# A change to a kernel

A Trainium2 kernel in raw Bass. Each change is traced through the code before it is run; then its result is given, and at the end why.

## The inputs

From the reference program:

~~~python
D_MODEL = 1024
BATCH = 1
SEQ = 128
DEPTH = 1
DEC_BATCH = 1
DEC_SEQ = 2048
PAST_LEN = 128
GRID_W = 64
D_HYENA = 512
D_RET = 512
N_RET_HEADS = 4
RET_HEAD_DIM = D_RET // N_RET_HEADS
RET_CHUNK = 128
SHORT_CONV = 3
FILTER_EMB = 33
FILTER_HIDDEN = 64
N_EXPERTS = 16
EC_CAPACITY_FACTOR = 2
D_EXPERT = 1024
ROPE_BASE = 10000.0
EPS = 1e-6
IN_COLS = 3 * D_HYENA + 4 * D_RET + 2 * D_MODEL
kernel_name = "hybrid_hyena_retention_ec_dit_step"
F32 = jnp.float32
~~~

The reference program's inputs, by name, type and shape:

~~~text
x_prompt: float32 [1, 128, 1024]
x_sample: float32 [1, 2048, 1024]
state_ret_fwd: float32 [1, 1, 4, 128, 128]
state_ret_bwd: float32 [1, 1, 4, 128, 128]
c: float32 [1, 1024]
c_ctx: float32 [1024]
w_mod: float32 [1, 1024, 6144]
b_mod: float32 [1, 6144]
norm1_g: float32 [1, 1024]
w_in: float32 [1, 1024, 5632]
hy_conv_w: float32 [1, 3, 1536]
hy_conv_b: float32 [1, 1536]
hy_f_w1: float32 [1, 33, 64]
hy_f_b1: float32 [1, 64]
hy_f_freq: float32 [1, 64]
hy_f_w2: float32 [1, 64, 64]
hy_f_b2: float32 [1, 64]
hy_f_w3: float32 [1, 64, 1024]
hy_decay: float32 [1, 1024]
hy_bias: float32 [1, 512]
ret_decay_fwd: float32 [1, 4]
ret_decay_bwd: float32 [1, 4]
ret_gn_g: float32 [1, 512]
w_hy_o: float32 [1, 512, 1024]
w_ret_o: float32 [1, 512, 1024]
w_out: float32 [1, 1024, 1024]
norm2_g: float32 [1, 1024]
w_router: float32 [1, 1024, 16]
w_e_gate: float32 [1, 16, 1024, 1024]
w_e_up: float32 [1, 16, 1024, 1024]
w_e_down: float32 [1, 16, 1024, 1024]
norm_f_g: float32 [1024]
~~~

## The kernel

This version passes the check below. Parts that the changes do not touch are left out, as marked.

~~~python
import numpy as np
import concourse.bass as bass
from concourse import mybir
from contextlib import ExitStack
F32 = mybir.dt.float32
I32 = mybir.dt.int32
BF16 = mybir.dt.bfloat16
F32R = mybir.dt.float32r
ALU = mybir.AluOpType
ACT = mybir.ActivationFunctionType
AX = mybir.AxisListType
P = 128
DM = 1024
KT = DM // P
LAT, CTX = 2048, 128
NLAT = LAT // P
NT = NLAT + 1
# ... lines 18 to 20 left out
HEADS, HD = 4, 128
NE, CAP, CCAP = 16, 2 * LAT // 16, 2 * CTX // 16
# ... lines 23 to 29 left out
        self.sem = sem
        self.steps, self.k, self.next = list(steps), len(steps), 0
        assert len(set(self.steps)) == self.k
    def give(self, eng):
        eng.sem_inc(self.sem, 2 * self.k)
    def at(self, rnd, step):
        return (rnd + 2) * self.k + self.steps.index(step) + 1
    def inc(self, step):
        assert self.steps[self.next % self.k] == step, (self.steps[self.next % self.k], step)
        self.next += 1
        return self.sem, 1
# ... lines 41 to 55 left out
    sb = lambda n, sh, dt=F32: ctx.enter_context(nc.sbuf_tensor(f"{phase}_{n}", sh, dt))
    pb = lambda n, sh: ctx.enter_context(nc.psum_tensor(f"{phase}_{n}", sh, F32))
# ... lines 58 to 61 left out
HAD = 16
def had(sp, *sems):
    for each in sems:
        for sem in each if isinstance(each, list) else [each]:
            sp.sem_inc(sem, HAD)
def retire(sp, s):
    for sem in s["last"]:
        sp.sem_clear(sem)
def take(v, k):
    return bass.ds(v, k)
# ... lines 72 to 149 left out
def phase_filters(nc, d, s):
# ... lines 151 to 156 left out
    with ExitStack() as ctx:
        sb, pb, sem, counted = makers(nc, ctx, s, "filters")
# ... lines 159 to 185 left out
        bank = pb("bank1", [P, 8, 512])
# ... lines 187 to 193 left out
        AL = counted("act_layer", ["a0", "a1", "a2", "a3", "a4", "s0", "a5", "s1", "a6", "s2", "a7", "s3", "a8", "s4",
# ... lines 195 to 197 left out
        PR, AR, GR = counted("pe_mod_row", ["row"]), counted("act_mod_row", ["row"]), counted("pool_mod_row", ["row"])
# ... lines 199 to 242 left out
                sp.wait_ge(GR.sem, GR.at(CH - 1, "row"))
# ... lines 244 to 270 left out
                    pe.wait_ge(AR.sem, AR.at(t - 1, "row"))
# ... lines 272 to 322 left out
                        pe.wait_ge(GR.sem, GR.at(3, "row"))
                        pe.wait_ge(AR.sem, AR.at(4, "row"))
# ... lines 325 to 368 left out
                    act.wait_ge(PR.sem, PR.at(t - 2, "row"))
                    act.activation(parts[:, t % 2, :], pm, ACT.Copy).then_inc(*AM.inc("parts"))
                def mod_row(t):
                    act.wait_ge(PR.sem, PR.at(t, "row"))
# ... lines 373 to 474 left out
                    g.wait_ge(AR.sem, AR.at(t, "row"))
                    g.tensor_tensor(mrow[:, cut], mrow[:, cut], bmod[:, cut], ALU.add).then_inc(*GR.inc("row"))
def layout(x):
# ... lines 478 to 505 left out
    gate, up = (x[n][0].reshape(NE, KT, P, KT, P).transpose(0, 3, 2, 1, 4).reshape(NE, KT, P, DM)
# ... lines 507 to 511 left out
    sb = lambda n, sh, dt=F32: ctx.enter_context(nc.sbuf_tensor(n, sh, dt))
    return {
        "own": [], "last": [], "stack": ExitStack(), "last_stack": ExitStack(),
        "ident": sb("ident", [P, P]),
# ... lines 516 to 541 left out
    act.activation(y, a, ACT.Exp, scale=-1.0).then_inc(done_a, 1)
    act.wait_ge(done_v, 2)
    act.activation(r, w, ACT.Ln).then_inc(done_a, 1)
def phase_tokens(nc, d, s):
    with ExitStack() as ctx:
        sb, pb, sem, counted = makers(nc, ctx, s, "tokens")
# ... lines 548 to 550 left out
        ssq = sb("ssq", [P, 2])
        rstd = sb("rstd", [P, 2])
        eps = sb("eps", [P, 1])
        xn = sb("xn", [P, DM])
        hT = sb("hT", [P, KT, P])
# ... lines 556 to 575 left out
        tp = pb("tp", [P, KT * P])
# ... lines 577 to 597 left out
        VB = counted("dve_back", ["qc", "qs1", "qs2", "q", "kc", "ks1", "ks2", "k",
                                         "s0", "s1", "s2", "s3"])
        GB = counted("pool_back", ["vzf", "vzb", "gs"])
        LOOP = NLAT - 2
        with nc.Block() as block:
# ... lines 603 to 668 left out
            def _(pe):
                PF.give(pe)
                PB.give(pe)
                def front(t, h):
                    pe.wait_ge(AF.sem, AF.at(t, "xn"))
                    pe.wait_ge(AF.sem, AF.at(t - 1, "h3"))
                    pe.wait_ge(VF.sem, VF.at(t - 1, "h7"))
                    for k in range(KT):
                        mm = pe.transpose(tp[:, P * k:P * k + P], xn[:, P * k:P * k + P], s["ident"][:])
                    mm.then_inc(*PF.inc("xT"))
# ... lines 679 to 721 left out
            def _(act):
# ... lines 723 to 731 left out
                def front(t, h, cond, k):
# ... lines 733 to 739 left out
                    act.wait_ge(VF.sem, VF.at(t, "rstd"))
# ... lines 741 to 744 left out
                    for m in range(KT // 2):
                        act.activation(hT[:, m, :], tp[:, P * m:P * m + P], ACT.Identity,
                                       bias=s["shift1"][:, m, cond:cond + 1], scale=s["scale1"][:, m, cond:cond + 1])\
# ... lines 748 to 782 left out
            def _(v):
# ... lines 784 to 789 left out
                def front(t, h, cond, k):
                    v.wait_ge(PF.sem, PF.at(t, "xT"))
                    v.wait_ge(hst, 16 * t + HAD)
                    v.wait_ge(AF.sem, AF.at(t - 1, "high"))
                    for m in range(KT // 2, KT):
                        v.tensor_scalar(hT[:, m, :], tp[:, P * m:P * m + P], s["scale1"][:, m, cond:cond + 1],
                                        s["shift1"][:, m, cond:cond + 1], ALU.mult, ALU.add).then_inc(*VF.inc(f"h{m}"))
                    v.wait_ge(AF.sem, AF.at(t, "high"))
                    v.wait_ge(VF.sem, VF.at(t, "h7"))
                    v.wait_ge(PB.sem, PB.at(t - 2, "g"))
                    v.tensor_tensor(hl[:, h].rearrange("p a b -> p (a b)"), hT[:].rearrange("p a b -> p (a b)"),
                                    hh[:, h].rearrange("p a b -> p (a b)").bitcast(F32), ALU.subtract)\
                     .then_inc(*VF.inc("low"))
                def norm(t, h):
                    v.wait_ge(AF.sem, AF.at(t, "sqrt"))
                    v.reciprocal(rstd[:, h:h + 1], rstd[:, h:h + 1]).then_inc(*VF.inc("rstd"))
                def turn(t, h, k, n, name):
                    v.wait_ge(PB.sem, PB.at(t, name))
                    if n == 0:
                        v.wait_ge(rld[h], 16 * (k + 1))
                    v.wait_ge(PB.sem, PB.at(t - 1, "kvb" if n else "qkT"))
                    v.wait_ge(VB.sem, VB.at(t, "q") if n else VB.at(t - 1, "k"))
                    heads = lambda a: a.rearrange("p (e c) -> p e c", e=HEADS)
                    v.tensor_tensor(heads(cosm[:]), heads(pq[n][:]),
                                    rope[:, h, 2 * n, :].unsqueeze(1).broadcast_to([P, HEADS, P]), ALU.mult)\
                     .then_inc(*VB.inc(name + "c"))
                    part = lambda a: a.rearrange("p (e g u c) -> p e g u c", e=HEADS, g=2, u=2)
                    sin = rope[:, h, 2 * n + 1, :].rearrange("p (g u c) -> p g u c", g=2, u=2)
                    for u in range(2):
                        v.tensor_tensor(part(sinm[:])[:, :, :, u, :], part(pq[n][:])[:, :, :, 1 - u, :],
                                        sin[:, :, u, :].unsqueeze(1).broadcast_to([P, HEADS, 2, 32]), ALU.mult)\
                         .then_inc(*VB.inc(f"{name}s{u + 1}"))
                    v.wait_ge(VB.sem, VB.at(t, name + "s2"))
                    v.tensor_tensor(qk[:, n, :], cosm[:], sinm[:], ALU.add).then_inc(*VB.inc(name))
# ... lines 824 to 859 left out
            def _(g):
# ... lines 861 to 863 left out
                def back(t, h, k):
                    g.wait_ge(AB.sem, AB.at(t, "v"))
                    g.wait_ge(PB.sem, PB.at(t - 1, "kvb"))
                    for n, name in enumerate(("vzf", "vzb")):
                        g.tensor_tensor(vz[:, n, :].rearrange("p (e c) -> p e c", e=HEADS),
                                        vs[:, h, :].rearrange("p (e c) -> p e c", e=HEADS),
                                        zeta[:, 4 * n:4 * n + 4].unsqueeze(2).broadcast_to([P, HEADS, P]), ALU.mult)\
                         .then_inc(*GB.inc(name))
                    g.wait_ge(AB.sem, AB.at(t, "silu"))
                    g.tensor_tensor(gs[:, h, :], gs[:, h, :], gn[:], ALU.mult).then_inc(*GB.inc("gs"))
# ... lines 874 to 882 left out
def phase_hyena_in(nc, d, s):
    GR = N2 // 4
    NB = len(COLUMNS)
    with ExitStack() as ctx:
        sb, pb, sem, counted = makers(nc, ctx, s, "hyin")
# ... lines 888 to 924 left out
        AZ = counted("act_z", sum([zs[m] + [f"c{m}"] for m in range(3)], []))
# ... lines 926 to 934 left out
        with nc.Block() as block:
# ... lines 936 to 975 left out
            def _(pe):
# ... lines 977 to 979 left out
                def turn(i, g):
                    if g < 2:
                        pe.wait_ge(VT.sem, VT.at(i - 1, f"T{GR - 1}" if g else "TC"))
                    else:
                        pe.wait_ge(VT.sem, VT.at(i, f"T{g - 2}"))
                    if g == 0:
                        pe.wait_ge(VC.sem, VC.at(i, "u"))
                    if g == GR:
                        pe.transpose(pt[:, 0, 0:P], u[:, LAT:TOK], s["ident"][:]).then_inc(*PT.inc("TC"))
                        return
                    for q in range(2):
                        at = K1 * (4 * g + 2 * q)
                        mm = pe.transpose(pt[:, g % 2, P * q:P * q + P], u[:, at:at + P], s["ident"][:])
                    mm.then_inc(*PT.inc(f"T{g}"))
# ... lines 994 to 1004 left out
                for i in range(CB):
                    for m in range(3):
                        slot = (3 * i + m) % 2
# ... lines 1008 to 1027 left out
            def _(act):
# ... lines 1029 to 1031 left out
                def split(i, m):
                    slot = (3 * i + m) % 2
# ... lines 1034 to 1058 left out
                for i in range(CB):
                    for m in range(3):
# ... lines 1061 to 1077 left out
                        act.activation(c[:, m % 2, 1:ZW - 1], z[:, 1:ZW - 1], ACT.Identity,
                                       bias=conv[:, i:i + 1, m, 3], scale=conv[:, i:i + 1, m, 1]).then_inc(*AZ.inc(f"c{m}"))
# ... lines 1080 to 1083 left out
            def _(v):
# ... lines 1085 to 1087 left out
                def split(i, m):
                    slot = (3 * i + m) % 2
# ... lines 1090 to 1093 left out
                def turned(i, g):
                    if g == GR:
                        v.wait_ge(PT.sem, PT.at(i, "TC"))
                        v.wait_ge(cst, 16 * i + HAD)
                        v.tensor_copy(uc[:], pt[:, 0, 0:P]).then_inc(*VT.inc("TC"))
                        return
                    v.wait_ge(PT.sem, PT.at(i, f"T{g}"))
                    v.wait_ge(PS.sem, PS.at(i, f"S{g - 2}") if g >= 2 else PS.at(i - 1, f"S{g + GR - 2}"))
                    v.tensor_copy(ut[:, g % 2, :], pt[:, g % 2, 0:256]).then_inc(*VT.inc(f"T{g}"))
# ... lines 1103 to 1144 left out
def phase_middle(nc, d, s):
# ... lines 1146 to 1151 left out
    with ExitStack() as ctx:
        sb, pb, sem, counted = makers(nc, ctx, s, "middle")
# ... lines 1154 to 1169 left out
        pr = sb("pr", [P, 4, 512])
# ... lines 1171 to 1187 left out
        rstd = sb("rstd5", [P, 2, HEADS])
# ... lines 1189 to 1192 left out
        bank = pb("bank4", [P, 8, 512])
        pk, pu, pq = bank[:, 0:2, :], bank[:, 2:4, :], bank[:, 4, :]
        pS, pO, pY = bank[:, 5, :], bank[:, 6, :], bank[:, 7, :]
        py, pcr, pcy = bank[:, 0:4, :], bank[:, 0:2, :], bank[:, 4, :]
# ... lines 1197 to 1215 left out
        VB = counted("dve_norm", [f"st{e}" for e in range(HEADS)] + ["spare"] + [f"mv{e}" for e in range(HEADS)] +
                   ["rstd"] + [f"n{e}" for e in range(HEADS)] + ["y"])
# ... lines 1218 to 1223 left out
        with nc.Block() as block:
# ... lines 1225 to 1302 left out
            def _(pe):
                for steps in (PS, PB, PF, PO, PY, PH):
                    steps.give(pe)
                def front(t):
                    m = t % SL
                    pe.wait_ge(ldp[m], 48 * (t // SL + 1))
                    for b in range(2):
                        rows = slice(64 * b, 64 * b + 64)
                        pe.wait_ge(AS.sem, AS.at(t - 1, f"k{b}"))
                        mm = pe.matmul(pk[:, b, :], tg[rows, m, P:2 * P], ks[rows, m, :], start=True, stop=True)
                    mm.then_inc(*PS.inc("k"))
                    for b in range(2):
                        rows = slice(64 * b, 64 * b + 64)
                        pe.wait_ge(VS.sem, VS.at(t - 1, f"a{b}"))
                        mm = pe.matmul(pu[:, b, :], tg[rows, m, 0:P], us[rows, m, :], start=True, stop=True)
                    mm.then_inc(*PS.inc("u"))
                def back(t):
                    m = t % SL
                    pe.wait_ge(VS.sem, VS.at(t, "a1"))
                    pe.wait_ge(AB.sem, AB.at(t - 1, "q"))
                    for b in range(2):
                        rows = slice(64 * b, 64 * b + 64)
                        mm = pe.matmul(pq[rows, :], tg[:, m, 256 + 64 * b:320 + 64 * b], a[:, t % 2, b, :],
                                       start=True, stop=True)
                    mm.then_inc(*PB.inc("q"))
# ... lines 1328 to 1354 left out
                def turn(r):
                    pe.wait_ge(VB.sem, VB.at(r, "y"))
                    pe.wait_ge(AY.sem, AY.at(r - 1, "yT"))
                    for e in range(HEADS):
                        cut = slice(P * e, P * e + P)
                        mm = pe.transpose(pY[:, cut], y[:, r % 2, cut], s["ident"][:])
                    mm.then_inc(*PY.inc("yT"))
# ... lines 1362 to 1407 left out
            def _(act):
                for steps in (AS, AB, AD, AY):
                    steps.give(act)
                def front(t):
                    act.wait_ge(PS.sem, PS.at(t, "k"))
                    for b in range(2):
                        act.wait_ge(VS.sem, VS.at(t - 2, f"a{b}"))
                        act.activation(kk[:, t % 2, b, :], pk[:, b, :], ACT.Copy).then_inc(*AS.inc(f"k{b}"))
                def back(t):
                    act.wait_ge(stp[t % 2], 16 * (t // 2) + HAD)
                    act.wait_ge(PB.sem, PB.at(t, "q"))
                    act.activation(q[:, t % 2, :], pq[:], ACT.Copy).then_inc(*AB.inc("q"))
# ... lines 1420 to 1423 left out
                def std(r):
                    act.wait_ge(VB.sem, VB.at(r, "mv3"))
                    act.activation(rstd[:, r % 2, :], mv[:, r % 2, :, 1], ACT.Sqrt, bias=eps[:]).then_inc(*AD.inc("std"))
                def copy(r):
                    h = r % 2
                    act.wait_ge(PY.sem, PY.at(r, "yT"))
                    act.wait_ge(st[h], 16 * (r // 2) + HAD)
                    act.activation(yT[:, h].rearrange("p a b -> p (a b)"), pY[:], ACT.Copy).then_inc(*AY.inc("yT"))
                    act.wait_ge(AY.sem, AY.at(r, "yT"))
                    act.dma_start(d["yret"][:, :, take(chunk(r) * P, P)], yT[:, h]).then_inc(st[h], 16)
                front(0)
                act.wait_ge(ldc, 32)
                act.activation(dec[:], lg[:], ACT.Exp, scale=float(P)).then_inc(cs, 1)
                for n in range(2):
                    for e in range(HEADS):
                        act.activation(xi[:, n, e, :], dist[:, 2 + n, :], ACT.Exp,
                                       scale=lg[:, 4 * n + e:4 * n + e + 1]).then_inc(cs, 1)
                act.wait_ge(cv, 8)
                act.activation(mask[:], mask[:], ACT.Exp).then_inc(ca, 1)
# ... lines 1443 to 1456 left out
            def _(v):
# ... lines 1458 to 1480 left out
                def norm(r):
                    m, h = r % SL, r % 2
                    v.wait_ge(AD.sem, AD.at(r, "std"))
                    v.reciprocal(rstd[:, h, :], rstd[:, h, :]).then_inc(*VB.inc("rstd"))
                    v.wait_ge(VB.sem, VB.at(r, "rstd"))
                    v.wait_ge(PY.sem, PY.at(r - 2, "yT"))
                    for e in range(HEADS):
                        cut = slice(P * e, P * e + P)
                        v.tensor_scalar(on[:, h, cut], pO[:, cut], mv[:, h, e, 0:1], rstd[:, h, e:e + 1],
                                        ALU.subtract, ALU.mult).then_inc(*VB.inc(f"n{e}"))
                    v.wait_ge(VB.sem, VB.at(r, "n3"))
                    v.tensor_tensor(y[:, h, :], on[:, h, :], gs[:, m, :], ALU.mult).then_inc(*VB.inc("y"))
                def hyena(i, groups):
# ... lines 1494 to 1496 left out
                    v.wait_ge(sty[h], 16 * (i // 2) + HAD)
# ... lines 1498 to 1507 left out
                for e in range(HEADS):
                    v.scalar_tensor_tensor(mask[:, e, :], dist[:, 1, :], lg[:, 4 + e:5 + e], mask[:, e, :],
                                           ALU.mult, ALU.add).then_inc(cv, 1)
                v.wait_ge(ca, 1)
                v.tensor_tensor(mask[:], mask[:], s["ident"][:].unsqueeze(1).broadcast_to([P, HEADS, P]), ALU.add)\
# ... lines 1513 to 1516 left out
                for r in range(ROUNDS):
# ... lines 1518 to 1526 left out
                    if r == DONE + 1:
                        v.wait_ge(cpe, 1)
                        for n, (x, k) in enumerate(((0, 0), (1, 1), (0, 1), (1, 0))):
                            v.tensor_tensor(pr[:, n, :], pcr[:, x, :], kc[:, k, :], ALU.mult).then_inc(cdv, 1)
                        v.wait_ge(cdv, 4)
                        v.tensor_tensor(pr[:, 0, :], pr[:, 0, :], pr[:, 1, :], ALU.subtract).then_inc(cdv, 1)
                        v.wait_ge(cdv, 5)
                        v.tensor_tensor(pr[:, 1, :], pr[:, 2, :], pr[:, 3, :], ALU.add).then_inc(cdv, 1)
# ... lines 1535 to 1548 left out
            def _(g):
# ... lines 1550 to 1553 left out
                def front(r):
                    m, h = r % SL, r % 2
                    g.wait_ge(ld[m], 80 * (r // SL) + (48 if r == NLAT else 80))
                    g.wait_ge(PO.sem, PO.at(r - 2, "o"))
                    for n, name in enumerate(("qf", "qb")):
                        g.tensor_tensor(qx[:, h, n, :], qkT[:, m, 0, :], xi[:, n].rearrange("p e c -> p (e c)"),
                                        ALU.mult).then_inc(*GF.inc(name))
# ... lines 1561 to 1575 left out
def phase_merge(nc, d, s):
    HC = KT // 2
    NB, BW = len(BLOCKS), BLOCKS[0][1]
    ROUNDS = 2 * NB
    with ExitStack() as ctx:
        sb, pb, sem, counted = makers(nc, ctx, s, "merge")
# ... lines 1582 to 1587 left out
        hT = sb("hT6", [P, 4, 2, BW])
# ... lines 1589 to 1593 left out
        gate = sb("gate", [P, 2, 2, BW])
# ... lines 1595 to 1597 left out
        py = pb("py6", [P, 2, 2, 512])
# ... lines 1599 to 1611 left out
        def last(steps, r, name, c):
            return steps.at(r, f"{name}{c - 2}") if c >= 2 else steps.at(r - 1, f"{name}{c + HC - 2}")
        with nc.Block() as block:
            @block.sync
            def _(sp):
                had(sp, st)
                def load_h(r, k):
# ... lines 1619 to 1621 left out
                    sp.dma_start(hT[:, k, :, 0:n], d["hT"][:, 2 * k:2 * k + 2, at:at + n]).then_inc(hld[k], 16)
# ... lines 1623 to 1678 left out
                for h in range(2):
                    sp.wait_ge(st[h], 16 * ROUNDS * HC // 2 + HAD)
                retire(sp, s)
            @block.tensor
            def _(pe):
                PS.give(pe)
                def body(r, half, n):
                    for c in range(HC):
                        p = c % 2
                        for j in range(2):
                            name = names[j]
                            pe.wait_ge(g_dve, 2 * (HC * half + c) + j + 1)
                            pe.wait_ge(AS.sem, last(AS, r, name, c))
# ... lines 1692 to 1698 left out
                        for j in range(2):
                            pe.wait_ge(VS.sem, last(VS, r, "ab"[j], c))
# ... lines 1701 to 1711 left out
            def _(act):
                for steps in (AS, AH, AY):
                    steps.give(act)
                def split_h(r, k):
# ... lines 1716 to 1718 left out
                    act.activation(hh[:, 2 * k:2 * k + 2, 0:n], hT[:, k, :, 0:n], ACT.Copy).then_inc(*AH.inc(f"h{k}"))
# ... lines 1720 to 1748 left out
                for r in range(ROUNDS):
# ... lines 1750 to 1753 left out
                    for c in range(HC):
                        for j in range(2):
                            act.wait_ge(VS.sem, last(VS, r, "ab"[j], c))
                            act.wait_ge(PS.sem, PS.at(r, f"{names[j]}{c}"))
                            act.activation(gate[:, c % 2, j, 0:n], pg[:, c % 2, j, 0:n], ACT.Sigmoid)\
# ... lines 1759 to 1775 left out
            def _(v):
                for steps in (VS, VH, VY):
                    steps.give(v)
                def split_h(r, k):
                    n = BLOCKS[r % NB][1]
                    v.wait_ge(AH.sem, AH.at(r, f"h{k}"))
                    v.tensor_tensor(hl[:, 2 * k:2 * k + 2, 0:n], hT[:, k, :, 0:n], hh[:, 2 * k:2 * k + 2, 0:n].bitcast(F32),
# ... lines 1783 to 1814 left out
                for r in range(ROUNDS):
# ... lines 1816 to 1819 left out
                    for c in range(HC):
# ... lines 1821 to 1834 left out
                        v.wait_ge(st[p], r * 32 + (16 * (c // 2) + HAD))
                        v.tensor_tensor(m[:, p, 0:n], py[:, p, 0, 0:n], gate[:, p, 0, 0:n], ALU.mult)\
# ... lines 1837 to 1839 left out
                        v.tensor_tensor(part[:, p, 0:n], py[:, p, 1, 0:n], gate[:, p, 1, 0:n], ALU.mult)\
                         .then_inc(*VS.inc(f"b{c}"))
                        v.wait_ge(VS.sem, VS.at(r, f"b{c}"))
                        v.tensor_tensor(m[:, p, 0:n], m[:, p, 0:n], part[:, p, 0:n], ALU.add)\
# ... lines 1844 to 1847 left out
ROW = DM + NE
def phase_out(nc, d, s):
    LOOP = NLAT - 2
    with ExitStack() as ctx:
        sb, pb, sem, counted = makers(nc, ctx, s, "out")
# ... lines 1853 to 1855 left out
        wr = sb("w_router", [P, KT, NE])
        gate = sb("gate1", [P, 2, DM])
        scale = sb("scale2", [P, 2, DM])
        shift = sb("shift2", [P, 2, DM])
        gn = sb("gn2", [P, DM])
        mh = sb("mT_high", [P, 2, KT, P], F32R)
        ml = sb("mT_low", [P, 2, KT, P], F32R)
        mT = sb("mT", [P, 2, KT, P])
        x = sb("x6", [P, 2, DM])
        t1 = sb("t1", [P, DM])
        junk = sb("junk6", [P, DM])
        row = sb("row", [P, 2, ROW])
        hT = sb("h2T", [P, 2, KT, P])
        ssq = sb("ssq6", [P, 2])
        eps = sb("eps6", [P, 1])
        mx = sb("mx", [P, 2])
        ex = sb("ex", [P, 2, NE])
# ... lines 1873 to 1879 stand in the diff
        w_act, w_dve = sem("w_high_ready"), sem("w_split")
        mld = [sem(f"ld_m{h}") for h in range(2)]
        ld = [sem(f"ld_t{h}") for h in range(2)]
        xst = [sem(f"st_x{h}") for h in range(2)]
        rst = [sem(f"st_row{h}") for h in range(2)]
        cv = sem("consts6")
        PF = counted("pe_proj", ["o"])
# ... lines 1887 to 1893 stand in the diff
            def _(sp):
                had(sp, xst, rst)
                def load(t, h, at):
                    sp.wait_ge(VF.sem, VF.at(t - 2, "low"))
                    sp.dma_start(mT[:, h], d["merged"][:, :, take(at, P)]).then_inc(mld[h], 16)
                def load_x(t, h, k):
                    sp.wait_ge(VB.sem, VB.at(t - 2, "h2a"))
                    sp.wait_ge(xst[h], 16 * k + HAD)
                    sp.dma_start(x[:, h, :], d["xs"][take(t, 1)]).then_inc(ld[h], 16)
                def stores(t, h, k, more):
# ... lines 1904 to 1910 stand in the diff
                def store_row(t, h):
                    at = t * P if isinstance(t, int) else sp.snap(t * P)
                    sp.wait_ge(VR.sem, VR.at(t, "row"))
                    sp.dma_start(d["h2"][take(at, P), :], row[:, h, :]).then_inc(rst[h], 16)
                load(0, 0, 0)
                for j, (c, k) in enumerate(PIECES):
                    sp.dma_start(w[:, k:k + 2, c:c + 512], d["w_out"][:, k:k + 2, c:c + 512]).then_inc(wld[j], 16)
                load(1, 1, P)
                sp.dma_start(wr[:], d["w_router"]).then_inc(ldw, 16)
                sp.dma_start(gn[:], d["norm2_g"].partition_broadcast(P)).then_inc(ldw, 16)
                for n in range(2):
                    for dst, col in ((gate, 2), (shift, 3), (scale, 4)):
                        sp.dma_start(dst[:, n, :], d["mod"][n:n + 1, DM * col:DM * col + DM].partition_broadcast(P))\
# ... lines 1924 to 1927 left out
                with sp.Fori(0, LOOP // 2, 1) as i:
# ... lines 1929 to 1931 left out
                for t in range(LOOP + 1, NT + 1):
                    if t < NT:
                        stores(t, t % 2, t // 2, t + 2 < NT)
                    store_row(t - 1, (t - 1) % 2)
                for h in range(2):
                    sp.wait_ge(xst[h], 16 * ((NT + 1 - h) // 2) + HAD)
                    sp.wait_ge(rst[h], 16 * ((NT + 1 - h) // 2) + HAD)
                retire(sp, s)
            @block.tensor
            def _(pe):
                PF.give(pe)
                PB.give(pe)
                PR.give(pe)
# ... lines 1945 to 1951 stand in the diff
                            if q % 2 == 0:
                                pe.wait_ge(w_dve, 4 * j + q // 2 + 1)
                            mm = product(pe, po[:, h, cols], (mh[:, h, q, :], ml[:, h, q, :]), (wh[:, q, cols], wl[:, q, cols]),
                                         q == 0, q == KT - 1)
                    mm.then_inc(*PF.inc("o"))
                def turn(t, h):
                    pe.wait_ge(VB.sem, VB.at(t, "h2"))
                    pe.wait_ge(AB.sem, AB.at(t - 1, "hT"))
                    pe.wait_ge(VB.sem, VB.at(t - 1, "hT"))
                    for q in range(KT):
                        mm = pe.transpose(tp[:, P * q:P * q + P], row[:, h, P * q:P * q + P], s["ident"][:])
                    mm.then_inc(*PB.inc("hT"))
# ... lines 1964 to 1972 stand in the diff
                front(1, 1, 0)
                turn(0, 0)
                with pe.Fori(0, LOOP // 2, 1) as i:
                    for h in range(2):
# ... lines 1977 to 1988 stand in the diff
                AF.give(act)
                AR.give(act)
                act.wait_ge(cv, 1)
                def front(t, h, k):
                    act.wait_ge(mld[h], 16 * (k + 1))
# ... lines 1994 to 2031 stand in the diff
                    v.wait_ge(AF.sem, AF.at(t, "high"))
                    v.tensor_tensor(ml[:, h].rearrange("p a b -> p (a b)"), mT[:, h].rearrange("p a b -> p (a b)"), mh[:, h].rearrange("p a b -> p (a b)").bitcast(F32),
                                    ALU.subtract).then_inc(*VF.inc("low"))
                VF.give(v)
                VR.give(v)
                front(0, 0)
                for j, (c, k) in enumerate(PIECES):
                    v.wait_ge(w_act, j + 1)
                    v.tensor_tensor(wl[:, k:k + 2, c:c + 512], w[:, k:k + 2, c:c + 512],
                                    wh[:, k:k + 2, c:c + 512].bitcast(F32), ALU.subtract).then_inc(w_dve, 1)
                front(1, 1)
                v.wait_ge(ldw, 16 * 8)
# ... lines 2044 to 2055 stand in the diff
                    v.wait_ge(VB.sem, VB.at(t, "rstd"))
                    v.scalar_tensor_tensor(row[:, h, 0:DM], x[:, h, :], ssq[:, h:h + 1], scale[:, n, :],
# ... lines 2058 to 2071 stand in the diff
                    v.tensor_scalar(s["aff"][:, take(t, 1), :].squeeze(1) if isinstance(t, int) else
                                    s["aff"][:, take(t, 1), :], ex[:, h, :], sm[:, h:h + 1], None, ALU.mult)\
# ... lines 2074 to 2088 stand in the diff
NS = len(STREAM)
LEAD = 2
RINGS = {"gu": 4, "d": 4}
STAGES = {"gu": 4, "d": KT}
CUT = DM // 4
def place(name):
# ... lines 2095 to 2098 left out
def phase_experts(nc, d, s):
    DIGITS = 15
    with ExitStack() as ctx:
        sb, pb, sem, counted = makers(nc, ctx, s, "experts")
# ... lines 2103 to 2107 left out
        pos, slot = lay[:, 0:3, :], lay[:, 3:5, :].rearrange("p a b -> p (a b)")
# ... lines 2109 to 2119 left out
        below = sb("below", [P, NLAT, CAP], BF16)
# ... lines 2121 to 2125 left out
        xs = sb("xg", [P, 3, ROW])
# ... lines 2127 to 2138 left out
        rms = sb("final_rms", [P, NT + 3])
# ... lines 2140 to 2148 left out
        bank = pb("bank9", [P, 8, 512])
        pg, pu, pd, pcx, px = bank[:, 0, :], bank[:, 1, :], bank[:, 2:6, :], bank[:, 6, :], bank[:, 7, :]
        pr, pi = bank[:, 2:4, :], bank[:, 7, SLOTS:SLOTS + 8]
# ... lines 2152 to 2159 left out
        RB = counted("dve_bits", ["cand", "bit", "count", "ml", "mc", "step", "thr"])
# ... lines 2161 to 2170 left out
        AX, VX = (counted(f"{n}_xT", [f"x{k}" for k in range(KT)]) for n in ("act", "dve"))
# ... lines 2172 to 2174 left out
        VM = counted("dve_below", [f"m{n}" for n in range(NLAT)] + ["mc"])
# ... lines 2176 to 2178 left out
        LOOP = NE - 2
        LAST = NE - 1
        BATCHES = [(0, 5), (5, 9), (9, 14), (14, NT)]
# ... lines 2182 to 2187 left out
        AF = counted("act_final", [n for b, (t0, t1) in enumerate(BATCHES) for n in [f"sq{t}" for t in range(t0, t1)] + [f"std{b}"]] +
                     ["r0", "r1", "r2", "rstd"])
        VF = counted("dve_final", ["one", "eps", "cid"] + [n for b, (t0, t1) in enumerate(BATCHES)
                                                          for n in [f"inv{b}"] + [f"y{t}" for t in range(t0, t1)]] +
# ... lines 2192 to 2196 left out
        SQUARES = {2: (0, 2), 3: (2, 5), 4: (5, 8), 5: (8, 11), 6: (11, 14), 7: (14, NT)}
        SCALED = {3: 0, 5: 1, 6: 2, 7: 3}
        def final(e):
            return isinstance(e, int) and e == LAST
        def tile_out(t):
            return d["y_sample"][t * P:t * P + P, :] if t < NLAT else d["y_prompt"]
        def experts(eng, body):
            with eng.Fori(0, LOOP // 2, 1) as i:
                for h in range(2):
                    body(i * 2 + h, h, i, True, True)
            for e in range(LOOP, NE):
                body(e, e % 2, e // 2, e + 1 < NE, e + 2 < NE)
        def ahead(e, at):
            return (e, at) if at < NS else (e + 1, at - NS)
        def back(e, kind, n):
            return (e, named(kind, n)) if n >= 0 else (e - 1, named(kind, n + COUNT[kind]))
        with nc.Block() as block:
            @block.sync
            def _(sp):
                sp.dma_start(band[:], d["band"]).then_inc(ldb, 16)
                for dst, src in ((seg, d["seg"]), (caps[:], d["caps"]), (slot[:], d["slot"])):
# ... lines 2218 to 2221 left out
                def loads(e):
                    for at, name in enumerate(STREAM):
                        kind, n = place(name)
                        j = n % STAGES[kind]
                        r, freed = back(e, kind, n - STAGES[kind])
# ... lines 2227 to 2229 left out
                        sp.dma_start(raw[kind][:, j:j + 1, :], d["w_stream"][take(e * NS + at, 1)].rearrange("e p c -> p e c"))\
                          .then_inc(rld[kind][j], 16)
                with sp.Fori(0, NE, 1) as e:
                    loads(e)
                sp.wait_ge(PW.sem, PW.at(NE - 1, "context"))
                retire(sp, s)
            @block.tensor
            def _(pe):
# ... lines 2238 to 2244 left out
                pe.transpose(pr[:, 0, 3 * P:4 * P], spread, s["ident"][:]).then_inc(*Q1.inc("prob"))
# ... lines 2246 to 2266 left out
                def turn(q, to):
                    for n, (at, m) in enumerate(GROUPS):
                        mm = pe.transpose(to[:, at:at + m], xs[0:m, n, P * q:P * q + P], s["ident"][0:m, 0:m])
                    mm.then_inc(*PX.inc(f"x{q}"))
# ... lines 2271 to 2284 left out
                def down(e, f):
                    w, j = f % RINGS["d"], f % 2
                    high, low = wh["d"], wl["d"]
                    first, last = f == 0, f == KT - 1
# ... lines 2289 to 2336 left out
            def _(act):
# ... lines 2338 to 2341 left out
                def split(e, at):
# ... lines 2343 to 2346 left out
                    act.wait_ge(PW.sem, PW.at(*back(e, kind, n - RINGS[kind])))
# ... lines 2348 to 2353 left out
                def turned(e, h, q, src):
                    act.wait_ge(PX.sem, PX.at(e, f"x{q}"))
                    act.activation(xh[:, h, q, :], src[:, 0:SLOTS], ACT.Copy).then_inc(*AX.inc(f"x{q}"))
# ... lines 2357 to 2366 left out
                def roots(b):
                    t0, t1 = BATCHES[b]
                    act.wait_ge(AF.sem, AF.at(0, f"sq{t1 - 1}"))
                    act.wait_ge(VF.sem, VF.at(0, "eps"))
                    act.activation(rms[:, t0:t1], rms[:, t0:t1], ACT.Sqrt, bias=eps[:]).then_inc(*AF.inc(f"std{b}"))
# ... lines 2372 to 2375 left out
                def body(e, h, k, one, two):
# ... lines 2377 to 2405 left out
                    if final(e):
                        for n, (at, m) in enumerate(GROUPS):
                            act.wait_ge(VF.sem, VF.at(0, f"s{n}"))
                            act.wait_ge(AF.sem, AF.at(0, f"r{n - 1}" if n else "std3"))
                            act.activation(junk[0:m, :], ye[0:m, n, :], ACT.Square, scale=DM ** -0.5,
                                           accum_out=rms[0:m, NT + n:NT + n + 1]).then_inc(*AF.inc(f"r{n}"))
                        act.wait_ge(AF.sem, AF.at(0, "r2"))
                        act.activation(rms[:, NT:NT + 3], rms[:, NT:NT + 3], ACT.Sqrt, bias=eps[:]).then_inc(*AF.inc("rstd"))
                experts(act, body)
            @block.vector
            def _(v):
# ... lines 2417 to 2427 left out
                v.tensor_copy(arr[:, 2, 0:P:8], s["aff"][:, NLAT, :]).then_inc(*R0.inc("ac"))
                v.wait_ge(ldb, 16)
                v.tensor_tensor(spread.rearrange("p (e g) -> p e g", g=8), s["aff"][:, NLAT, :].unsqueeze(2).broadcast_to([P, NE, 8]),
                                band[:].unsqueeze(1).broadcast_to([P, NE, 8]), ALU.mult).then_inc(*R0.inc("as"))
                v.wait_ge(Q1.sem, Q1.at(0, "prob"))
                v.tensor_copy(prob[:].rearrange("p a b -> p (a b)"), pr[:, 0, 0:3 * P]).then_inc(*R0.inc("prob"))
# ... lines 2434 to 2443 left out
                for i in range(DIGITS):
# ... lines 2445 to 2449 left out
                    for n, src in enumerate((flat_l, few[:])):
                        for j in range(3):
                            mm = v.tensor_scalar(passing[n][j], src, cand[:, n, j:j + 1].bitcast(F32), 0.0, ALU.is_ge, ALU.add,
                                                 accum_out=cnt[:, 3 * n + j:3 * n + j + 1])
                    mm.then_inc(*RB.inc("count"))
                    v.wait_ge(QB.sem, QB.at(i, "sum"))
                    for n, (name, cap) in enumerate((("ml", CAP), ("mc", CCAP))):
                        v.tensor_scalar(met[:, n, :], pi[:, 3 * n:3 * n + 3], float(cap), 0.0, ALU.is_ge, ALU.add,
                                        accum_out=digit[:, n:n + 1]).then_inc(*RB.inc(name))
# ... lines 2459 to 2465 left out
                for n, name in enumerate(("gl", "gc")):
                    v.tensor_scalar(parts(over, n), parts(prob, n), t(n), 0.0, ALU.is_gt, ALU.add,
                                    accum_out=cnt[:, n:n + 1]).then_inc(*R1.inc(name))
# ... lines 2469 to 2489 left out
                v.tensor_tensor(tie[:], tie[:], over[:], ALU.add).then_inc(*R1.inc("sel"))
# ... lines 2491 to 2499 left out
                v.tensor_copy(pos[:].rearrange("p a b -> p (a b)"), pr[:, 1, 0:3 * P]).then_inc(*R1.inc("pos"))
# ... lines 2501 to 2523 left out
                def turned(e, h, q, src):
                    v.wait_ge(AX.sem, AX.at(e, f"x{q}"))
                    v.tensor_tensor(xl[:, h, q, :], src[:, 0:SLOTS], xh[:, h, q, :].bitcast(F32), ALU.subtract)\
                     .then_inc(*VX.inc(f"x{q}"))
                def keep(e, h):
# ... lines 2529 to 2535 left out
                    v.tensor_copy(vals[0:CCAP, h, 2:3], xs[0:CCAP, 2, take(e + DM, 1)]).then_inc(*VK.inc("v2"))
                def scaled(b):
                    t0, t1 = BATCHES[b]
# ... lines 2539 to 2618 left out
                        v.wait_ge(AF.sem, AF.at(0, "rstd"))
# ... lines 2620 to 2726 left out
~~~

## The check

Each version is built for the chip and then run in the instruction-level simulator with its race detector on. The run must end, and the outputs must be finite and agree with the reference within bounds. A version can fail by a data race, a semaphore race, a deadlock, NaN or inf, wrong values, a read of memory that it has not written, or a refusal by the build. The simulator fills memory that was never written with NaN and refuses most reads of bytes that still belong to an earlier tile.

## Change 1, to the kernel above

~~~diff
--- before.py
+++ after.py
@@ -1873,7 +1873,7 @@
         sm = sb("sm", [P, 2])
         po = pb("po", [P, 2, DM])
         tp = pb("tp6", [P, DM])
-        pr = pb("pr", [P, NE])
+        pr = pb("pr", [P, 2, NE])
         ldw = sem("ld_w6")
         PIECES = [(512 * j, k) for j in range(2) for k in range(0, KT, 2)]
         wld = [sem(f"ld_wout{j}") for j in range(len(PIECES))]
@@ -1887,7 +1887,7 @@
         PB, PR = counted("pe_turn", ["hT"]), counted("pe_router", ["r"])
         AF, VF = counted("act_m", ["high"]), counted("dve_m", ["low"])
         AB, AR = counted("act_rows", ["sq", "std", "hT"]), counted("act_router", ["ex"])
-        VB = counted("dve_rows", ["t1", "x", "rstd", "h2a", "h2", "hT"])
+        VA, VB = counted("dve_sums", ["t1", "x"]), counted("dve_rows", ["rstd", "h2a", "h2", "hT"])
         VR = counted("dve_router", ["mx", "rs", "aff", "row"])
         with nc.Block() as block:
             @block.sync
@@ -1904,7 +1904,7 @@
                     at, ahead = (t * P, (t + 2) * P) if isinstance(t, int) else (sp.snap(t * P), sp.snap((t + 2) * P))
                     if more:
                         load(t + 2, h, ahead)
-                    sp.wait_ge(VB.sem, VB.at(t, "x"))
+                    sp.wait_ge(VA.sem, VA.at(t, "x"))
                     sp.dma_start(d["xacc"][take(at, P), :], x[:, h, :]).then_inc(xst[h], 16)
                     if more:
                         load_x(t + 2, h, k + 1)
@@ -1945,7 +1945,7 @@
                 def front(t, h, k):
                     pe.wait_ge(AF.sem, AF.at(t, "high"))
                     pe.wait_ge(VF.sem, VF.at(t, "low"))
-                    pe.wait_ge(VB.sem, VB.at(t - 2, "t1"))
+                    pe.wait_ge(VA.sem, VA.at(t - 2, "t1"))
                     for j in range(2):
                         cols = slice(512 * j, 512 * j + 512)
                         for q in range(KT):
@@ -1964,9 +1964,9 @@
                 def router(t, h):
                     pe.wait_ge(VB.sem, VB.at(t, "hT"))
                     pe.wait_ge(AB.sem, AB.at(t, "hT"))
-                    pe.wait_ge(AR.sem, AR.at(t - 1, "ex"))
+                    pe.wait_ge(AR.sem, AR.at(t - 2, "ex"))
                     for q in range(KT):
-                        mm = pe.matmul(pr[:], hT[:, h, q, :], wr[:, q, :], start=(q == 0), stop=(q == KT - 1))
+                        mm = pe.matmul(pr[:, h, :], hT[:, h, q, :], wr[:, q, :], start=(q == 0), stop=(q == KT - 1))
                     mm.then_inc(*PR.inc("r"))
                 front(0, 0, 0)
                 pe.wait_ge(ldw, 16 * 8)
@@ -1977,12 +1977,12 @@
                         front(i * 2 + (h + 2), h, i + 1)
                         router(i * 2 + h, h)
                         turn(i * 2 + (h + 1), 1 - h)
-                for t in range(LOOP, NT):
-                    if t + 2 < NT:
-                        front(t + 2, t % 2, (t + 2) // 2)
-                    router(t, t % 2)
-                    if t + 1 < NT:
-                        turn(t + 1, (t + 1) % 2)
+                front(NT - 1, 0, (NT - 1) // 2)
+                router(NT - 3, 0)
+                turn(NT - 2, 1)
+                router(NT - 2, 1)
+                turn(NT - 1, 0)
+                router(NT - 1, 0)
             @block.scalar
             def _(act):
                 AB.give(act)
@@ -1994,38 +1994,45 @@
                     act.wait_ge(PF.sem, PF.at(t - 2, "o"))
                     act.activation(mh[:, h].rearrange("p a b -> p (a b)"),
                                    mT[:, h].rearrange("p a b -> p (a b)"), ACT.Copy).then_inc(*AF.inc("high"))
-                def back(t, h, k, more):
-                    act.wait_ge(VB.sem, VB.at(t, "x"))
+                def norm(t, h):
+                    act.wait_ge(VA.sem, VA.at(t, "x"))
                     act.activation(junk[:], x[:, h, :], ACT.Square, scale=DM ** -0.5, accum_out=ssq[:, h:h + 1])\
                        .then_inc(*AB.inc("sq"))
                     act.wait_ge(AB.sem, AB.at(t, "sq"))
                     act.activation(ssq[:, h:h + 1], ssq[:, h:h + 1], ACT.Sqrt, bias=eps[:]).then_inc(*AB.inc("std"))
-                    if more:
-                        front(t + 2, h, k + 1)
+                def turned(t, h):
                     act.wait_ge(PB.sem, PB.at(t, "hT"))
                     act.wait_ge(PR.sem, PR.at(t - 2, "r"))
                     act.activation(hT[:, h, 0:4].rearrange("p a b -> p (a b)"), tp[:, 0:512], ACT.Copy)\
                        .then_inc(*AB.inc("hT"))
                 def router(t, h):
                     act.wait_ge(VR.sem, VR.at(t, "mx"))
-                    act.activation(ex[:, h, :], pr[:], ACT.Exp, bias=mx[:, h:h + 1], accum_out=sm[:, h:h + 1])\
+                    act.activation(ex[:, h, :], pr[:, h, :], ACT.Exp, bias=mx[:, h:h + 1], accum_out=sm[:, h:h + 1])\
                        .then_inc(*AR.inc("ex"))
                 front(0, 0, 0)
                 for j, (c, k) in enumerate(PIECES):
                     act.wait_ge(wld[j], 16)
                     act.activation(wh[:, k:k + 2, c:c + 512], w[:, k:k + 2, c:c + 512], ACT.Copy).then_inc(w_act, 1)
                 front(1, 1, 0)
-                back(0, 0, 0, True)
+                norm(0, 0)
+                front(2, 0, 1)
+                turned(0, 0)
                 with act.Fori(0, LOOP // 2, 1) as i:
                     for h in range(2):
-                        back(i * 2 + (h + 1), 1 - h, i + h, True)
+                        norm(i * 2 + (h + 1), 1 - h)
+                        front(i * 2 + (h + 3), 1 - h, i + h + 1)
+                        turned(i * 2 + (h + 1), 1 - h)
                         router(i * 2 + h, h)
-                for t in range(LOOP + 1, NT + 1):
-                    if t < NT:
-                        back(t, t % 2, t // 2, t + 2 < NT)
-                    router(t - 1, (t - 1) % 2)
+                norm(NT - 2, 1)
+                turned(NT - 2, 1)
+                norm(NT - 1, 0)
+                router(NT - 3, 0)
+                router(NT - 2, 1)
+                turned(NT - 1, 0)
+                router(NT - 1, 0)
             @block.vector
             def _(v):
+                VA.give(v)
                 VB.give(v)
                 v.memset(eps[:], EPS).then_inc(cv, 1)
                 def front(t, h):
@@ -2044,12 +2051,13 @@
                 v.scalar_tensor_tensor(scale[:], scale[:], 1.0, gn[:].unsqueeze(1).broadcast_to([P, 2, DM]),
                                        ALU.add, ALU.mult).then_inc(cv, 1)
                 v.wait_ge(cv, 2)
-                def back(t, h, k, n, more):
+                def total(t, h, k, n):
                     v.wait_ge(PF.sem, PF.at(t, "o"))
-                    v.tensor_tensor(t1[:], po[:, h, :], gate[:, n, :], ALU.mult).then_inc(*VB.inc("t1"))
+                    v.tensor_tensor(t1[:], po[:, h, :], gate[:, n, :], ALU.mult).then_inc(*VA.inc("t1"))
                     v.wait_ge(ld[h], 16 * (k + 1))
-                    v.wait_ge(VB.sem, VB.at(t, "t1"))
-                    v.tensor_tensor(x[:, h, :], x[:, h, :], t1[:], ALU.add).then_inc(*VB.inc("x"))
+                    v.wait_ge(VA.sem, VA.at(t, "t1"))
+                    v.tensor_tensor(x[:, h, :], x[:, h, :], t1[:], ALU.add).then_inc(*VA.inc("x"))
+                def norm(t, h, k, n):
                     v.wait_ge(AB.sem, AB.at(t, "std"))
                     v.reciprocal(ssq[:, h:h + 1], ssq[:, h:h + 1]).then_inc(*VB.inc("rstd"))
                     v.wait_ge(rst[h], 16 * k + HAD)
@@ -2058,14 +2066,14 @@
                                            ALU.mult, ALU.mult).then_inc(*VB.inc("h2a"))
                     v.wait_ge(VB.sem, VB.at(t, "h2a"))
                     v.tensor_tensor(row[:, h, 0:DM], row[:, h, 0:DM], shift[:, n, :], ALU.add).then_inc(*VB.inc("h2"))
-                    if more:
-                        front(t + 2, h)
+                def turned(t, h):
                     v.wait_ge(PB.sem, PB.at(t, "hT"))
                     v.wait_ge(PR.sem, PR.at(t - 2, "r"))
                     v.tensor_copy(hT[:, h, 4:8].rearrange("p a b -> p (a b)"), tp[:, 512:DM]).then_inc(*VB.inc("hT"))
+                def largest(t, h):
+                    v.wait_ge(PR.sem, PR.at(t, "r"))
+                    v.tensor_reduce(mx[:, h:h + 1], pr[:, h, :], AX.X, ALU.max, negate=True).then_inc(*VR.inc("mx"))
                 def router(t, h):
-                    v.wait_ge(PR.sem, PR.at(t, "r"))
-                    v.tensor_reduce(mx[:, h:h + 1], pr[:], AX.X, ALU.max, negate=True).then_inc(*VR.inc("mx"))
                     v.wait_ge(AR.sem, AR.at(t, "ex"))
                     v.reciprocal(sm[:, h:h + 1], sm[:, h:h + 1]).then_inc(*VR.inc("rs"))
                     v.wait_ge(VR.sem, VR.at(t, "rs"))
@@ -2074,15 +2082,31 @@
                      .then_inc(*VR.inc("aff"))
                     v.tensor_scalar(row[:, h, DM:ROW], ex[:, h, :], sm[:, h:h + 1], None, ALU.mult)\
                      .then_inc(*VR.inc("row"))
-                back(0, 0, 0, 0, True)
+                total(0, 0, 0, 0)
+                norm(0, 0, 0, 0)
+                front(2, 0)
+                turned(0, 0)
                 with v.Fori(0, LOOP // 2, 1) as i:
                     for h in range(2):
-                        back(i * 2 + (h + 1), 1 - h, i + h, 0, True)
+                        total(i * 2 + (h + 1), 1 - h, i + h, 0)
+                        norm(i * 2 + (h + 1), 1 - h, i + h, 0)
+                        front(i * 2 + (h + 3), 1 - h)
+                        turned(i * 2 + (h + 1), 1 - h)
+                        largest(i * 2 + h, h)
                         router(i * 2 + h, h)
-                for t in range(LOOP + 1, NT + 1):
-                    if t < NT:
-                        back(t, t % 2, t // 2, int(t == NLAT), t + 2 < NT)
-                    router(t - 1, (t - 1) % 2)
+                last, k = NT - 1, (NT - 1) // 2
+                total(last - 1, 1, k - 1, 0)
+                norm(last - 1, 1, k - 1, 0)
+                total(last, 0, k, 1)
+                turned(last - 1, 1)
+                largest(last - 2, 0)
+                norm(last, 0, k, 1)
+                router(last - 2, 0)
+                largest(last - 1, 1)
+                router(last - 1, 1)
+                turned(last, 0)
+                largest(last, 0)
+                router(last, 0)
 SLOTS = CAP + CCAP
 GROUPS = [(0, P), (P, P), (CAP, CCAP)]
 STREAM = ["g0", "u0"] + sum([[f"g{f}", f"u{f}", f"d{f - 1}"] for f in range(1, KT)], []) + [f"d{KT - 1}"]
~~~

### Trace

1. The diff, hunk by hunk.
 - `pr` goes from `[P, NE]` to `[P, 2, NE]`: 2 × 16 × 4 = 128 bytes per partition in PSUM.
 - `VB` loses `t1` and `x`, which move to a new counter `VA`.
 - SP `stores` waits on `VA` "x".
 - PE `front` waits on `VA` "t1" of t-2.
 - PE `router` waits on `AR` "ex" of t-2 instead of t-1 and writes `pr[:, h, :]`.
 - The PE tail is unrolled: front 16, router 14, turn 15, router 15, turn 16, router 16.
 - ACT `back` is split into `norm`, `front` and `turned`. The tail is norm 15, turned 15, norm 16, router 14, router 15, turned 16, router 16.
 - DVE `back` is split into `total`, `norm`, `front` and `turned`, and `largest` is taken out of `router`. The tail is total 15, norm 15, total 16, turned 15, largest 14, norm 16, router 14, largest 15, router 15, turned 16, largest 16, router 16.

2. Constants. NLAT = 16, NT = 17, LOOP = 14. The Fori has 7 trips of two halves. The DVE loop totals tiles 1 to 14 and routes tiles 0 to 13. Its last front is 13 + 3 = 16, which is NT - 1. ACT matches. PE fronts tiles 2 to 15 in the loop and 16 in the tail. Every tile is covered once.

3. The `VA` counter. `VA.give(v)` adds 2·2 = 4. `VA.at(0, "t1")` is 2·2 + 0 + 1 = 5 and `VA.at(0, "x")` is 6. PE's first front waits for `VA.at(-2, "t1")` = 1, met by the give. Steps are issued t1, x, t1, x, including total 15 followed by total 16, so the assertion in `inc` holds. `VB` now runs rstd, h2a, h2, hT for each tile. In the tail, hT 15 comes before rstd 16, so that order holds too.

4. The other counters in the tail. `AB` sees sq 15, std 15, hT 15, sq 16, std 16, hT 16, in order. `AR` sees 14, 15, 16. `VR` sees mx 14, then rs, aff, row 14, then mx 15 and so on. The build-time assertions on step order pass.

5. A middle trip, i = 3, h = 0. DVE runs total 7, norm 7, front 9, turned 7, largest 6, router 6. Norm 7 has h = 1 and k = 3 and waits `v.wait_ge(rst[h], 16 * k + HAD)` = 64. `rst[1]` holds the 16 from `had` plus the stores of rows 1, 3 and 5, which is 64. Row 5 was finished by router 5 in the preceding half. This wait is met.

6. The first trips by the same rule. Norm 0 has k = 0 and waits for 16, which `had(sp, xst, rst)` supplies. Norm 2 has k = 1 and waits for 32, needing the store of row 0. DVE's router 0 precedes norm 2. In the loop, norm(t+1) comes only before router(t), so it needs row t-1, already routed.

7. Does the tail keep that distance? `last, k = NT - 1, (NT - 1) // 2` gives 16 and 8. `norm(last, 0, k, 1)` waits for `rst[0]` ≥ 16·8 + 16 = 144. `rst[0]` receives 16 from `had` and 16 for each even row. Rows 0, 2, 4, 6, 8, 10 and 12 are seven stores: 16 + 112 = 128. The eighth must be row 14.

8. Who issues the store of row 14? SP's tail calls `store_row(t - 1, (t - 1) % 2)` at t = 15, and `store_row` begins with `sp.wait_ge(VR.sem, VR.at(t, "row"))`. The row 14 step is incremented in DVE's `router(last - 2, 0)`, at the `tensor_scalar` into `row[:, h, DM:ROW]`. That call stands after `norm(last, 0, k, 1)` on the same DVE queue. The Trainium skill's PSUM page states that the VectorE queue is strict FIFO, so router 14 cannot pass the blocked norm 16.

9. Can another increment fill the gap? The printed increments of `rst` are the single `had` and the `then_inc(rst[h], 16)` of `store_row`. SP's closing wait for h = 0 is 16·((17 + 1)//2) + 16 = 160, that is nine even stores, confirming one per tile. At norm 16 only seven can have happened. The cycle closes: DVE norm 16 needs the row 14 store, SP needs `VR` row 14, and `VR` row 14 needs DVE past norm 16. The old tail ran router 14 before back 16, so it lacked this cycle. This is a deadlock on every schedule.

10. Does execution reach that wait? Total 16 needs PE front 16, whose inputs high 16 and low 16 come from the last loop half, and t1 of 14, also done. SP `stores(14)` loads x for tile 16 within its loop. Turned 15 needs turn 15, which needs h2 15 from norm 15. Largest 14 needs router 14 on PE, with hT 14 and ex 12 both done. ACT's norm 16 waits only for x 16, so std 16 is delivered. DVE therefore arrives at the `rst[0]` wait.

11. The relaxed `pr` reuse. Both halves of `pr` lie within 128 bytes, hence one 2 KiB bank, on all four quadrants. PE router(t+1) waits for hT(t+1) from both engines and ex(t-1). Up to t = 14, largest(t) on DVE follows hT(t+1), and ex(t) on ACT follows hT(t+1). No printed wait orders either read against PE's router(t+1) write. The bytes differ, but the skill says that a TensorE write with a VectorE or ScalarE read in one bank and quadrant collides even at different columns.

12. How likely is that overlap before the hang? In the loop a whole projection, front(t+3), stands on PE between turn(t+1) and router(t+1), so the short reads normally finish first. In the tail router 15 directly follows turn 15, and largest 14 directly follows turned 15, so overlap is plausible. A detector that orders accesses by bank and semaphores alone could report it from router 1 onward; one that goes by bytes would see disjoint columns.

13. Start flags in the shared bank. Each router group finishes on PE before the next group's `start` clears the bank's bits, since matmuls complete in order. Finished data is kept when bits are cleared, so the sums stay right.

14. Weighing. The deadlock at DVE norm 16 follows from exact counts, 128 against 144, and no schedule avoids it. The bank conflict on `pr` is a real second fault, but whether it is reported first depends on timing and on how the detector treats different columns of one bank. The forecast is a hang in the tail of `phase_out`, with a reported PSUM race as the main alternative.

Verdict before the run: it deadlocks (chance of passing: 2 in 100).

### Result

The version failed with a data race.

~~~text
PsumBankConflict: PSUM bank conflict (core 0): PE WRITE(out_pr) and the earlier Activation READ(out_pr) both use PSUM bank 6, partitions 0-31, and nothing orders them: the earlier instruction is Activation instruction #853 and engine PE is only synchronized with Activation instructions through #852.
Prior Instruction I-11750 : ACT Activation wait:S[out_dve_router]>=R[Activation_tmp_11747] out=[dt.float32@out_ex_set:[[32, 128], [1, 16]], dt.float32@out_sm_set:[[2, 128], [1, 1]]] in=[dt.float32@out_pr_set:[[32, 128], [1, 16]], dt.float32@out_mx_set:[[2, 128], [1, 1]], 1, 0] func=ActivationFunctionType.Exp  update:S[out_act_router]++1
Current Instruction I-11531 :  PE Matmult wait:S[out_act_router]>=R[PE_tmp_11356] out=[dt.float32@out_pr_set+16:[[32, 128], [1, 16]]] in=[dt.float32@out_w_router_set:[[128, 128], [1, 16]], dt.float32@out_h2T_set+1024:[[2048, 128], [1, 128]]] start_tensor_calc=True stop_tensor_calc=False tile_size=(128, 128) tile_position=(0, 0) 
~~~

## Trying a fix

Step 11: PE writes `out_pr+16` in bank 6, while Activation #853 reads `out_pr` and PE is synchronized only through #852. Each half of `pr` needs its own bank, which keeps the `t - 2` wait. Steps 7 to 9 hold too: `router(last - 2, 0)` must precede `norm(last, 0, k, 1)`.

~~~diff
--- before.py
+++ after.py
@@ -1874,5 +1874,5 @@
         po = pb("po", [P, 2, DM])
         tp = pb("tp6", [P, DM])
-        pr = pb("pr", [P, 2, NE])
+        pr = pb("pr", [P, 2, 512])
         ldw = sem("ld_w6")
         PIECES = [(512 * j, k) for j in range(2) for k in range(0, KT, 2)]
@@ -1967,5 +1967,5 @@
                     pe.wait_ge(AR.sem, AR.at(t - 2, "ex"))
                     for q in range(KT):
-                        mm = pe.matmul(pr[:, h, :], hT[:, h, q, :], wr[:, q, :], start=(q == 0), stop=(q == KT - 1))
+                        mm = pe.matmul(pr[:, h, 0:NE], hT[:, h, q, :], wr[:, q, :], start=(q == 0), stop=(q == KT - 1))
                     mm.then_inc(*PR.inc("r"))
                 front(0, 0, 0)
@@ -2008,5 +2008,5 @@
                 def router(t, h):
                     act.wait_ge(VR.sem, VR.at(t, "mx"))
-                    act.activation(ex[:, h, :], pr[:, h, :], ACT.Exp, bias=mx[:, h:h + 1], accum_out=sm[:, h:h + 1])\
+                    act.activation(ex[:, h, :], pr[:, h, 0:NE], ACT.Exp, bias=mx[:, h:h + 1], accum_out=sm[:, h:h + 1])\
                        .then_inc(*AR.inc("ex"))
                 front(0, 0, 0)
@@ -2073,5 +2073,5 @@
                 def largest(t, h):
                     v.wait_ge(PR.sem, PR.at(t, "r"))
-                    v.tensor_reduce(mx[:, h:h + 1], pr[:, h, :], AX.X, ALU.max, negate=True).then_inc(*VR.inc("mx"))
+                    v.tensor_reduce(mx[:, h:h + 1], pr[:, h, 0:NE], AX.X, ALU.max, negate=True).then_inc(*VR.inc("mx"))
                 def router(t, h):
                     v.wait_ge(AR.sem, AR.at(t, "ex"))
@@ -2101,6 +2101,6 @@
                 turned(last - 1, 1)
                 largest(last - 2, 0)
+                router(last - 2, 0)
                 norm(last, 0, k, 1)
-                router(last - 2, 0)
                 largest(last - 1, 1)
                 router(last - 1, 1)
~~~

The halves of `pr` fall in two banks, and `ex` of t - 2 follows both reads of the half that PE rewrites. PSUM holds four banks of `po`, two of `tp` and two of `pr`, exactly eight, if no left-out tensor takes one. Router 14 needs only `mx` 14 and `ex` 14, and ACT's norm 16 needs only `x` 16, so the eighth even store can bring `rst[0]` to 144. An ordering slip in left-out lines is the remaining risk. Chance of passing: 91 in 100.

The patched version passed the check.

The run confirms both cures together: `pr` in two banks and router 14 ahead of norm 16, with no chip run. Neither cure was tested alone. The patch gives up DVE's norm 16 ahead of router 14, while the reordered totals and the `t - 2` wait stay. The forecast's eight PSUM banks assumed no left-out tensor; the pass agrees. The printed lines show no further place to mend.

## Why change 1 failed

The Trainium skill's PSUM page makes bank and quadrant the unit of a collision, even at disjoint columns. Before the change, `AR.at(t - 1, "ex")` protected the single buffer. For the tail, a wait on a store must not stand in an in-order queue ahead of the step that releases that store.

A chip could be harmed by the bank fault: if the accesses overlap, the page gives `PSUM_COLLISION` and wrong reads. Overlap is not run.

The trace in hindsight. Step 14 went wrong in ranking. Step 11 found the exact pair: "No printed wait orders either read against PE's router(t+1) write". Step 12 then asked how likely an overlap in time was, and step 14 put the hang first because it was certain. Step 12 named a detector that goes by bank and semaphores, which could report from router 1 onward, but step 14 did not follow that case through and left the report to timing and to the treatment of columns. The order is already missing at router 1 against ex 0, in the first loop trip, while the hang is at norm of tile 16 in the tail. The page's rule, guard by bank and quadrant and not by address, together with that position, would have put the race first.

Steps 7 to 9 hold on the deadlock. The failing run stopped before it, so that hang is not run. The patched version lacks it, since router 14 now stands ahead of norm 16.

To carry over. When a PSUM buffer is split into halves and a reuse wait is relaxed from t-1 to t-2, check that each half has its own 2 KiB bank, or that waits still order the accesses of different engines wherever the halves share a bank and a quadrant. Treat an unordered pair of engines in one bank and quadrant as a fault at its first occurrence, ahead of a certain hang later in the run.
